# A change to a kernel

A Trainium2 kernel in raw Bass. Each change is traced through the code before it is run; then its result is given, and at the end why.

## The inputs

From the reference program:

~~~python
D_MODEL = 1024
BATCH = 1
SEQ = 1024
DEPTH = 2
DEC_BATCH = 1
DEC_SEQ = 32
PAST_LEN = 1024
CHUNK = 64
Q_BLOCK = 128
N_EVEN = (DEPTH + 1) // 2
N_ODD = DEPTH // 2
MLA_HEADS = 8
MLA_Q_LORA = 256
MLA_KV_LORA = 128
MLA_NOPE = 64
MLA_ROPE = 32
MLA_V = 64
ROPE_THETA = 10000.0
MLA_SCALE = (MLA_NOPE + MLA_ROPE) ** -0.5
SWA_HEADS = 8
SWA_KV_HEADS = 2
SWA_HD = 64
WINDOW = 128
WINDOW_CHUNKS = WINDOW // CHUNK
SWA_SCALE = SWA_HD ** -0.5
DSA_HEADS = 8
DSA_KV_HEADS = 2
DSA_HD = 128
IDX_HEADS = 8
IDX_DIM = 64
TOPK_MAX = 256
DSA_SCALE = DSA_HD ** -0.5
IDX_W_SCALE = (IDX_HEADS * IDX_DIM) ** -0.5
EVEN_IN = MLA_Q_LORA + MLA_KV_LORA + MLA_ROPE + (SWA_HEADS + 2 * SWA_KV_HEADS) * SWA_HD
EVEN_OUT = MLA_HEADS * MLA_V + SWA_HEADS * SWA_HD
ODD_IN = (DSA_HEADS + 2 * DSA_KV_HEADS) * DSA_HD + IDX_HEADS * IDX_DIM + IDX_DIM + IDX_HEADS
ODD_OUT = DSA_HEADS * DSA_HD
D_FF = 2816
CONV_W = 3
REL_BUCKETS = 32
REL_MAX_DIST = 1024
REL_HEADS = 8
LN_EPS = 1e-5
~~~

The reference program's inputs, by name, type and shape:

~~~text
x_prompt: float32 [1, 1024, 1024]
x_sample: float32 [1, 32, 1024]
cache_mla_latent: float32 [1, 1, 1024, 128]
cache_mla_kpe: float32 [1, 1, 1024, 32]
cache_swa_k: float32 [1, 1, 128, 2, 64]
cache_swa_v: float32 [1, 1, 128, 2, 64]
cache_dsa_k: float32 [1, 1, 1024, 2, 128]
cache_dsa_v: float32 [1, 1, 1024, 2, 128]
cache_dsa_idx_k: float32 [1, 1, 1024, 64]
state_ffn_conv: float32 [2, 1, 2, 5632]
c_prompt: float32 [1, 1024]
c_sample: float32 [1, 1024]
rel_bias: float32 [32, 8]
w_ada: float32 [2, 1024, 6144]
b_ada: float32 [2, 6144]
ln_mix_g: float32 [2, 1024]
ln_mix_b: float32 [2, 1024]
ln_ffn_g: float32 [2, 1024]
ln_ffn_b: float32 [2, 1024]
w_in_even: float32 [1, 1024, 1184]
g_q_lora: float32 [1, 256]
g_kv_lora: float32 [1, 128]
w_uq: float32 [1, 256, 768]
w_ukv: float32 [1, 128, 1024]
swa_sinks: float32 [1, 8]
w_out_even: float32 [1, 1024, 1024]
w_in_odd: float32 [1, 1024, 2120]
w_out_odd: float32 [1, 1024, 1024]
ffn_w_in: float32 [2, 1024, 5632]
ffn_conv_w: float32 [2, 3, 5632]
ffn_conv_b: float32 [2, 5632]
ffn_w_out: float32 [2, 2816, 1024]
~~~

## The kernel

This version passes the check below. Parts that the changes do not touch are left out, as marked.

~~~python
from contextlib import ExitStack, contextmanager
import numpy as np
import concourse.bass as bass
from concourse import mybir
F32 = mybir.dt.float32
F32R = mybir.dt.float32r
ALU = mybir.AluOpType
ACT = mybir.ActivationFunctionType
AX = mybir.AxisListType
P = 128
D = 1024
KT = D // P
TP, TS = 1024, 32
N = TP + TS
# ... lines 15 to 38 left out
class Chain:
    def __init__(self, eng, sem):
        self.eng, self.sem, self.n, self.extra = eng, sem, 0, 0
    def link(self, ins, standing=None):
        self.issue(ins)
        self.wait(standing)
# ... lines 45 to 47 left out
    def wait(self, standing=None):
        self.eng.wait_ge(self.sem, self.extra + self.n)
        if standing:
            self.eng.sem_inc(standing, 1)
# ... lines 52 to 78 left out
    def sb(self, name, shape, ctx=None, dtype=F32):
# ... lines 80 to 96 left out
def toeplitz(m, j0, width, rows=P):
    return bass.AP(m.biasd.tensor, REL_BASE - TP + j0,
                   [[REL_LEN - 1, rows], [P * REL_LEN, HEADS], [1, width]])
# ... lines 100 to 108 left out
    S = {n: m.sem(f"down{tag}_{n}") for n in names}
# ... lines 110 to 188 left out
def norm_stage(m, layer, part, split=None, final=False, ahead=()):
    nc, ps = m.nc, m.ps
    tag = f"{layer}{part}"
    names = ("centred", "squared", "summed", "mean", "inv", "root", "chain", "scaled", "shifted", "h_act", "h_dve",
             "hi", "stored")
    S = {n: m.sem(f"ln{tag}_{n}") for n in names}
    base = 48 * (layer + part) + 24 * (1 - part)
    SHARE = 4
    with ExitStack() as c:
        rs = m.sb("rs" + tag, [P, N], c)
        cols = [slice(t * NT, (t + 1) * NT) for t in range(NTOK)]
        with nc.Block() as block:
# ... lines 201 to 262 left out
            def _(dve):
                chain = Chain(dve, S["chain"])
# ... lines 265 to 268 left out
                def inverse(t):
                    dve.wait_ge(S["summed"], t + 1)
                    chain.link(nc.vector.tensor_scalar(rs[:, cols[t]], ps[:, NTOK + t, 0:NT], LN_EPS, None, ALU.add))
# ... lines 272 to 302 left out
def wait(eng, sem, value):
    if not isinstance(value, int) or value > 0:
        eng.wait_ge(sem, value)
# ... lines 306 to 334 left out
def ffn_stage(m, layer, hh, hl, ring, ctx):
# ... lines 336 to 349 left out
    names = ("w_lo", "u_ready", "u_moved", "down_ready", "added", "staged", "tap0", "tap2", "silu",
             "convolved", "gated", "kept", "zeroed", "scaled", "turns", "chain")
    S = {n: m.sem(f"ffn{layer}_{n}") for n in names}
# ... lines 353 to 363 left out
    with nc.Block() as block:
        @block.sync
        def _(sp):
            for kind, j, n, f, tiles, downs in plan.walk():
                def body(r):
                    for b in range(2):
# ... lines 370 to 372 left out
                        wait(sp, S["w_lo"], i - 1)
# ... lines 374 to 386 left out
        def _(pool):
# ... lines 388 to 395 left out
            for item in plan.walk():
                kind, j, n, f, tiles, downs = item
                def body(r):
# ... lines 399 to 410 left out
                    if kind == "up":
# ... lines 412 to 416 left out
                        wait(pool, S["convolved"], at)
                        wait(pool, S["kept"], at)
# ... lines 419 to 425 left out
        def _(pe):
# ... lines 427 to 446 left out
            for kind, j, n, f, tiles, downs in plan.walk():
                def body(r):
# ... lines 449 to 451 left out
                    for b in range(2):
                        i = tiles + 2 * r + b
                        pe.wait_ge(S["w_lo"], i + 1)
                        for t in range(NTOK):
# ... lines 456 to 458 left out
                            if kind == "up":
                                if first and downs and n > 1:
                                    wait(pe, S["added"], downs * KT * NTOK - UNITS + bank + 1)
                                else:
                                    wait(pe, S["u_moved"], (j + r) * UNITS + (bank + 1 - UNITS))
                                mm = product(bank, b, hh, hl, cols, range(KT), range(KT), KT)
                                mm.then_inc(S["u_ready"], 1)
                            else:
                                ups = plan.starts[f + 1] + 1 if f < 3 else FT
                                if first:
                                    if b == 0 and t == 0:
                                        pe.wait_ge(S["gated"], j + n)
                                    wait(pe, S["u_moved"], (ups - 1) * UNITS + bank + 1)
# ... lines 472 to 477 left out
        def _(act):
# ... lines 479 to 481 left out
            for kind, j, n, f, tiles, downs in plan.walk():
                if kind == "down":
                    continue
                def body(r):
# ... lines 486 to 495 left out
                    wait(act, S["gated"], at)
# ... lines 497 to 504 left out
        def _(dve):
            chain = Chain(dve, S["chain"])
# ... lines 507 to 514 left out
            for at_item, (kind, j, n, f, tiles, downs) in enumerate(items):
# ... lines 516 to 523 left out
                def up(r):
# ... lines 525 to 528 left out
                    for tap in (1, 2):
                        for half in (1, 0):
# ... lines 531 to 537 left out
                            else:
                                chain.link(ins)
# ... lines 540 to 546 left out
                    chain.link(nc.vector.tensor_tensor(y[:, 0], y[:, 0], y[:, 1], ALU.mult))
# ... lines 548 to 554 left out
                    chain.link(ins)
# ... lines 556 to 584 left out
                if hi > lo:
                    if hi - lo == 1:
                        body(lo)
                    else:
                        with chain.loop(hi, per, lo) as r:
# ... lines 590 to 619 left out
def attention_stage(m, tag, blocks, kind, q_of, k_of, v_of, dv, rows, out_tile, bias_w=0, bias_of=None,
                    bias_added=None, sink=False, index=None, sels=None, out=None, osb=None):
# ... lines 622 to 624 left out
    names = ("q_staged", "s_ready", "max_ready", "p_ready", "t_ready", "t_moved", "o_ready", "o_moved",
             "inv_ready", "chain", "turns") + ("pchain", "pool_turns") * bool(bias_w) + \
        ("mask_ready", "relu_free", "qi_staged") * bool(index)
    S = {n: m.sem(f"{tag}_{n}") for n in names}
    s_free = S["max_ready"] if bias_w else S["p_ready"]
    vector_moves = not bias_w
    c = ExitStack()
    with c:
# ... lines 633 to 638 left out
        bm = m.sb(tag + "bm", [P, 2, bias_w], c) if bias_w else None
# ... lines 640 to 672 left out
        def slots(eng, p, slot, chain=None, per=0, peel=False):
# ... lines 674 to 679 left out
            if first < 3:
                with chain.loop(3, per, first) if chain else eng.Fori(first, 3) as t:
# ... lines 682 to 695 left out
        def move(eng, p, t, u):
            kb, nq = p["kb"], p["kb"].nq
            if vector_moves:
                wait(eng, S["o_ready"], count(p, t, u) - 1)
# ... lines 700 to 719 left out
        with nc.Block() as block:
            @block.gpsimd
            def _(pool):
                chain = Chain(pool, S["pchain"]) if bias_w else None
# ... lines 724 to 735 left out
                for p in plan:
# ... lines 737 to 739 left out
                    def body(t):
                        for u in range(2):
                            n = count(p, t, u)
                            wait(pool, S["s_ready"], n - 1)
                            if bias_w:
                                wait(pool, s_free, n - 1)
                                bt = bias_of(t + 4 * u, kb)
                                to = bm[0:nq, u, 0:kb.nk]
                                standing = S["pool_turns"]
                                if sel:
                                    if u == 0 and index:
                                        pool.wait_ge(S["mask_ready"], sel.n + 1)
                                    chain.link(nc.gpsimd.tensor_tensor(to, bt, sel.score[0:nq, 0:kb.nk], ALU.add))
                                else:
                                    chain.link(nc.gpsimd.tensor_copy(to, bt), standing)
                                if masked:
                                    chain.link(nc.gpsimd.memset(bm[0:CHUNK, u, kb.nk - CHUNK:kb.nk], NEG), standing)
                            nc.gpsimd.tensor_copy(qst[rows(u), u, 0:nq], q_of(t, u, kb)).then_inc(S["q_staged"], 1)
# ... lines 758 to 761 left out
                    per = 2 * (1 + masked) if bias_w else 0
# ... lines 763 to 765 left out
                    if first < 4:
                        with chain.loop(4, per, int(first)) if chain else pool.Fori(int(first), 4) as t:
                            body(t)
            @block.tensor
            def _(pe):
                def scores(p, t, u):
                    kb, n = p["kb"], count(p, t, u)
                    pe.wait_ge(S["q_staged"], n + 1)
                    wait(pe, s_free, n - 1)
                    s = kb.bank(ps, u)
                    for n0 in range(0, kb.nk, 512):
                        n1 = min(kb.nk, n0 + 512)
                        mm = nc.tensor.matmul(s[:, n0:n1], qst[rows(u), u, 0:kb.nq], k_of(t, u, kb, n0, n1),
                                              start=True, stop=not bias_added)
                        if bias_added:
                            mm = nc.tensor.matmul(s[:, n0:n1], m.ident[0:kb.nq, 0:kb.nq],
                                                  bias_added(t + 4 * u, kb)[:, n0:n1], start=False, stop=True)
                    mm.then_inc(S["s_ready"], 1)
                def transposes(p, t, u):
                    kb, nq = p["kb"], p["kb"].nq
                    pe.wait_ge(S["p_ready"], count(p, t, u) + 1)
                    for g in range(p["G"]):
                        wait(pe, S["t_moved"], t_group(p, t, u) + (g - len(kb.t_banks) + 1))
# ... lines 789 to 792 left out
                def values(p, t, u):
                    kb, nq, n = p["kb"], p["kb"].nq, count(p, t, u)
                    pe.wait_ge(S["t_moved"], t_group(p, t, u) + p["G"])
                    wait(pe, S["o_moved"], n if kb.wide else n - 1)
# ... lines 797 to 800 left out
                def outputs(p, first):
                    kb, nq = p["kb"], p["kb"].nq
                    pe.wait_ge(S["o_moved"], p["pair"] + 8)
                    for g in range(OG):
                        wait(pe, S["t_moved"], first + g - len(kb.t_banks) + 1)
# ... lines 806 to 811 left out
                def index_scores(p, h):
# ... lines 813 to 815 left out
                    for j, (a, b) in enumerate(s.chunks):
                        wait(pe, S["t_moved"], g + j - 1)
                        nc.tensor.matmul(ps[0:nq, 4 + (g + j) % 2, 0:b - a], qist[r, h // 2 % 2, 0:nq],
                                         index["k"][r, k0 + a:k0 + b], start=True, stop=True).then_inc(S["t_ready"], 1)
                def slot(p, t, u):
                    for k, do in ((2, scores), (1, transposes), (0, values)):
                        at = after(p, t, u, k)
                        if at:
                            do(*at)
                    if index:
                        for h in index_heads(p, 2 * t + u):
                            index_scores(p, h)
                scores(plan[0], 0, 0)
                scores(plan[0], 0, 1)
                transposes(plan[0], 0, 0)
                for p in plan:
                    slots(pe, p, lambda t, u: slot(p, t, u))
                    if p["prev"]:
                        outputs(p["prev"], p["O_prev"])
                    slot(p, 3, 0)
                    slot(p, 3, 1)
                outputs(last, last["end"])
            @block.scalar
            def _(act):
                def exps(p, t, u):
                    kb, nq, n = p["kb"], p["kb"].nq, count(p, t, u)
                    act.wait_ge(S["max_ready"], n + 1)
                    wait(act, S["inv_ready"], n - 1)
                    if not bias_w:
                        prev = after(p, t, u, -2)
                        if prev:
                            wait(act, S["t_ready"], t_group(*prev) + prev[0]["G"])
                    src = prob[0:nq, u, 0:kb.nk] if bias_w else kb.bank(ps, u)
                    ins = nc.scalar.activation(prob[0:nq, u, 0:kb.nk], src, ACT.Exp, bias=stat[0:nq, u, 1:2],
                                               accum_out=stat[0:nq, u, 2:3])
                    if sink:
                        ins = nc.scalar.activation(stat[0:nq, u, 4:5], stat[0:nq, u, 5:6], ACT.Exp,
                                                   bias=stat[0:nq, u, 1:2])
                    ins.then_inc(S["p_ready"], 1)
                def normed(p, t, u):
                    kb, nq, n = p["kb"], p["kb"].nq, count(p, t, u)
                    act.wait_ge(S["o_ready"], n + 1)
                    act.wait_ge(S["inv_ready"], n + 1)
                    cols = bass.ds((t + 4 * u) * dv, dv)
                    nc.scalar.activation(osb[0:nq, p["n"] % 2, cols], ps[0:nq, kb.o_banks[u], 0:dv], ACT.Copy,
                                         scale=stat[0:nq, u, 3:4]).then_inc(S["o_moved"], 1)
                def index_relu(p, k):
                    for h in index_heads(p, k - 1):
                        s, g = p["index"], i_group(p, h)
                        nq = s.kb.nq
                        wait(act, S["relu_free"], s.units0 + max(0, h - 1) * s.C)
                        for j, (a, b) in enumerate(s.chunks):
                            act.wait_ge(S["t_ready"], g + j + 1)
                            nc.scalar.activation(relu[0:nq, h % 2, a:b], ps[0:nq, 4 + (g + j) % 2, 0:b - a], ACT.Relu) \
                                .then_inc(S["t_moved"], 1)
                def slot(p, t, u, skip_move=False):
                    if not (vector_moves or skip_move):
                        move(act, p, t, u)
                        if index:
                            index_relu(p, 2 * t + u)
                    for k, do in ((1, exps), (-1, normed)):
                        at = after(p, t, u, k)
                        if at:
                            do(*at)
                exps(plan[0], 0, 0)
                for p in plan:
                    slots(act, p, lambda t, u: slot(p, t, u), peel=True)
                    if not vector_moves:
                        move(act, p, 3, 0)
                        if p["prev"]:
                            outputs_moved(act, p["prev"], p["O_prev"])
                    slot(p, 3, 0, skip_move=True)
                    slot(p, 3, 1)
                normed(last, 3, 1)
                if not vector_moves:
                    outputs_moved(act, last, last["end"])
            @block.vector
            def _(dve):
                chain = Chain(dve, S["chain"])
                def maxima(p, t, u, meanwhile=None):
                    kb, nq, nk, n = p["kb"], p["kb"].nq, p["kb"].nk, count(p, t, u)
                    dve.wait_ge(S["s_ready"], n + 1)
                    s = kb.bank(ps, u)
                    wait(dve, S["p_ready"], n - 1)
                    if sink:
                        chain.issue(nc.vector.tensor_copy(stat[0:nq, u, 5:6], m.sinks[0:nq, bass.ds(t + 4 * u, 1)]))
                    if bias_w:
                        prev = after(p, t, u, -2)
                        if prev:
                            wait(dve, S["t_ready"], t_group(*prev) + prev[0]["G"])
                        dve.sem_inc(S["turns"], 1)
                        chain.issue(nc.vector.tensor_tensor_reduce(
                            out=prob[0:nq, u, 0:nk], in0=s, in1=bm[0:nq, u, 0:nk], scale=1.0,
                            scalar=stat[0:nq, u, 5:6] if sink else m.negs[0:nq],
                            op0=ALU.add, op1=ALU.max, accum_out=stat[0:nq, u, 0:1]))
                        if meanwhile:
                            inverse(*meanwhile)
                        chain.wait()
                        nc.vector.tensor_scalar(stat[0:nq, u, 1:2], stat[0:nq, u, 0:1], -1.0, None, ALU.mult) \
                            .then_inc(S["max_ready"], 1)
                    else:
                        if not kb.sample and not bias_added:
                            chain.link(nc.vector.memset(s[0:CHUNK, nk - CHUNK:nk], NEG))
                        ins = nc.vector.tensor_reduce(stat[0:nq, u, 1:2], s, AX.X, ALU.max, negate=True)
                        if sink:
                            chain.link(ins)
                            ins = nc.vector.scalar_tensor_tensor(stat[0:nq, u, 1:2], stat[0:nq, u, 5:6], -1.0,
                                                                 stat[0:nq, u, 1:2], ALU.mult, ALU.min)
                        ins.then_inc(S["max_ready"], 1)
                def inverse(p, t, u):
                    nq, n = p["kb"].nq, count(p, t, u)
                    dve.wait_ge(S["p_ready"], n + 1)
                    wait(dve, S["o_moved"], n - 1)
                    if sink:
                        chain.link(nc.vector.tensor_tensor(stat[0:nq, u, 2:3], stat[0:nq, u, 2:3],
                                                           stat[0:nq, u, 4:5], ALU.add))
                    nc.vector.reciprocal(stat[0:nq, u, 3:4], stat[0:nq, u, 2:3]).then_inc(S["inv_ready"], 1)
                def select(s, k):
                    sc = s.score[0:s.kb.nq, 0:s.kb.nk]
                    for n in range(2 * k):
                        chain.issue(nc.vector.match_replace(sc, best[0:s.kb.nq], sc, TAKEN) if n % 2 else
                                    nc.vector.max(best[0:s.kb.nq], sc))
                        yield n
                        chain.wait(S["turns"])
                def mask(s):
                    sc = s.score[0:s.kb.nq, 0:s.kb.nk]
                    ins = nc.vector.tensor_scalar(sc, sc, TAKEN / 2, NEG, ALU.is_gt, ALU.mult)
                    if not s.kb.sample:
                        chain.link(ins)
                        ins = nc.vector.memset(s.score[0:CHUNK, s.kb.nk - CHUNK:s.kb.nk], NEG)
                    ins.then_inc(S["mask_ready"], 1)
                def index_sum(p, k, i):
                    s = p["index"]
                    h, j = index_heads(p, k - 1)[i // s.C], i % s.C
                    g, kb, nq, (a, b) = i_group(p, h), s.kb, s.kb.nq, s.chunks[j]
                    if h == j == 0:
                        wait(dve, S["q_staged"], p["pair"])
                    dve.wait_ge(S["t_moved"], g + j + 1)
                    wi = index["w"][0:nq, kb.q0 // P, h:h + 1]
                    sc, src = s.score[0:nq, a:b], relu[0:nq, h % 2, a:b]
                    if h == 0:
                        ins = nc.vector.tensor_scalar(sc, src, wi, None, ALU.mult)
                    else:
                        dve.wait_ge(S["relu_free"], s.units0 + (h - 1) * s.C + j + 1)
                        ins = nc.vector.scalar_tensor_tensor(sc, src, wi, sc, ALU.mult, ALU.add)
                    ins.then_inc(S["relu_free"], 1)
                def summed(s):
                    dve.wait_ge(S["relu_free"], s.units0 + 8 * s.C)
                    if not s.kb.sample:
                        chain.link(nc.vector.memset(s.score[0:CHUNK, s.kb.nk - CHUNK:s.kb.nk], NEG))
                def slot(p, t, u):
                    at = after(p, t, u, 1)
                    if at:
                        maxima(*at, meanwhile=(p, t, u) if bias_w else None)
                    if vector_moves:
                        move(dve, p, t, u)
                        if p["prev"] and isinstance(t, int) and (t, u) == (3, 0):
                            outputs_moved(dve, p["prev"], p["O_prev"])
                    if not (at and bias_w):
                        inverse(p, t, u)
                    if index:
                        k = 2 * t + u
                        pieces = len(index_heads(p, k - 1)) * p["C"]
                        rounds = SEL_ROUNDS[k] if p["select"] and k < 6 else 0
                        early = max(0, pieces - 2 * rounds)
                        for i in range(early):
                            index_sum(p, k, i)
                        if rounds:
                            for n in select(p["select"], rounds):
# ... lines 985 to 992 left out
                for p in plan:
                    per = 3 if sink else 1 if bias_w else int(not p["kb"].sample)
                    slots(dve, p, lambda t, u: slot(p, t, u), chain, 2 * per)
# ... lines 996 to 1001 left out
def entry_stage(m, lat, kpe, cq, rope, qs, ks, vs, R):
    nc, d, ps = m.nc, m.d, m.ps
    with ExitStack() as c:
        CW = 512
# ... lines 1006 to 1013 left out
        rows = m.sb("modrows", [P, 2, CW], c)
# ... lines 1015 to 1026 left out
        S = {n: m.sem(n) for n in names}
# ... lines 1028 to 1049 left out
        with nc.Block() as block:
# ... lines 1051 to 1069 left out
            def _(act):
# ... lines 1071 to 1080 left out
                def chunk(n):
# ... lines 1082 to 1085 left out
                    nc.scalar.activation(rows[at, g % 2], ps[at, UB + n % 2], ACT.Copy).then_inc(S["rowed"], 1)
# ... lines 1087 to 1117 left out
            def _(pe):
# ... lines 1119 to 1136 left out
                def turn(g):
# ... lines 1138 to 1142 left out
                    for j in range(TILES):
                        mm = nc.tensor.matmul(ps[:, 7, P * j:P * (j + 1)], rows[:, g % 2, P * j:P * (j + 1)], m.ident[:],
# ... lines 1145 to 1177 left out
            def _(dve):
                nc.vector.memset(rows[:], 0.0).then_inc(S["rows_zeroed"], 1)
# ... lines 1180 to 1230 left out
def latent_norms(m, lat, kpe, cq, ks, vs, btile, R):
    nc, d, ps = m.nc, m.d, m.ps
    with ExitStack() as c:
        sq = m.sb("sqe", [P, 3, N], c)
        rs = m.sb("rse", [P, 2, N], c)
        S = {n: m.sem("ln_e_" + n) for n in ("squared", "summed", "chain", "inv", "root", "normed", "out", "bias_loaded")}
        with nc.Block() as block:
            @block.sync
            def _(sp):
                sp.dma_start(btile[:], toeplitz(m, TP - P, 256)).then_inc(S["bias_loaded"], 16)
                outs = [(d["kpeT"][:, 0:TP], kpe[R, 0:TP]), (d["kpeT"][:, TP:N], kpe[R, TP + PAST:NKEYS]),
                        (d["swakT"][:, 0:P], ks[:, TP - P:TP]),
                        (d["swakT"][:, P:2 * P], ks[:, TP + TS:SWA_COLS]),
                        (d["swav"][0], vs[:, 7]), (d["swav"][1, 0:P - TS], vs[TS:P, 8]),
                        (d["swav"][1, P - TS:P], vs[0:TS, 9]),
                        (d["latT"][:, 0:TP], lat[:, 0:TP]), (d["latT"][:, TP:N], lat[:, TP + PAST:NKEYS])]
                for i, (to, src) in enumerate(outs):
                    if i == len(outs) - 2:
                        sp.wait_ge(S["normed"], 1)
                    sp.dma_start(to, src).then_inc(S["out"], 16)
                sp.wait_ge(S["out"], 16 * len(outs))
            @block.scalar
            def _(act):
                nc.scalar.activation(sq[:, 2, 0:TP], lat[:, 0:TP], ACT.Square)
                nc.scalar.activation(sq[:, 2, TP:N], lat[:, TP + PAST:NKEYS], ACT.Square).then_inc(S["squared"], 1)
                nc.scalar.activation(sq[:, 0:2], cq[:], ACT.Square).then_inc(S["squared"], 1)
                for i in (1, 0):
                    act.wait_ge(S["inv"], 2 - i)
                    nc.scalar.activation(rs[:, i], rs[:, i], ACT.Sqrt).then_inc(S["root"], 1)
            @block.tensor
            def _(pe):
                for i, srcs in ((1, (2,)), (0, (0, 1))):
                    pe.wait_ge(S["squared"], 2 - i)
                    for t in range(NTOK):
                        for n, j in enumerate(srcs):
                            mm = nc.tensor.matmul(ps[:, i * NTOK + t, 0:NT], m.ones[:], sq[:, j, t * NT:(t + 1) * NT],
                                                  start=n == 0, stop=n == len(srcs) - 1)
                    mm.then_inc(S["summed"], 1)
            @block.vector
            def _(dve):
                chain = Chain(dve, S["chain"])
                chain.link(nc.vector.tensor_scalar(m.gq[:, 0:2], m.gq[:, 0:2], MLA_SCALE, None, ALU.mult))
                for i, factor in ((1, D / 128), (0, D / 256)):
                    dve.wait_ge(S["summed"], 2 - i)
                    for t in range(NTOK):
                        ins = nc.vector.tensor_scalar(rs[:, i, t * NT:(t + 1) * NT], ps[:, i * NTOK + t, 0:NT],
                                                      factor, RMS_EPS, ALU.mult, ALU.add)
                    chain.link(ins)
                    nc.vector.reciprocal(rs[:, i], rs[:, i]).then_inc(S["inv"], 1)
                dve.wait_ge(S["root"], 1)
                for a, b, r0 in ((0, TP, 0), (TP + PAST, NKEYS, TP)):
                    ins = nc.vector.scalar_tensor_tensor(lat[:, a:b], lat[:, a:b], m.gq[:, 2:3],
                                                         rs[:, 1, r0:r0 + b - a], ALU.mult, ALU.mult)
                ins.then_inc(S["normed"], 1)
                dve.wait_ge(S["root"], 2)
                for i in range(2):
                    nc.vector.scalar_tensor_tensor(cq[:, i], cq[:, i], m.gq[:, i:i + 1], rs[:, 0], ALU.mult, ALU.mult)
                dve.wait_ge(S["bias_loaded"], 16)
                nc.vector.memset(btile[0:CHUNK, :, 256 - CHUNK:256], NEG)
                nc.vector.memset(btile[CHUNK:P, :, 0:CHUNK], NEG)
def even_mixer(m):
    d = m.d
    with ExitStack() as outer:
        lat = m.sb("lat", [P, NKEYS], outer)
        kpe = m.sb("kpe", [P, NKEYS], outer)
        cq = m.sb("cq", [P, 2, N], outer)
        rope = m.sb("rope", [P, 2, N], outer)
        R = slice(64, 96)
        with ExitStack() as mid:
            qs = m.sb("qs", [P, 4, N], mid)
            ks = m.sb("ks", [P, SWA_COLS], mid)
            vs = m.sb("vs", [P, 10, P], mid)
            entry_stage(m, lat, kpe, cq, rope, qs, ks, vs, R)
            with ExitStack() as c:
                btile = m.sb("bswa", [P, HEADS, 256], c)
                latent_norms(m, lat, kpe, cq, ks, vs, btile, R)
                blocks = [Keys(b * P, P, [(c0 * P, P, c0) for c0 in range(max(0, b - 1), b + 1)]) for b in range(8)]
                blocks.append(Keys(TP, TS, [(TP, P, 8), (TP + P, TS, 9)], sample=True))
                def rows(u):
                    return slice(64 * u, 64 * u + 64)
                def q_of(t, u, kb):
                    return row(qs[rows(u)], t)[:, kb.q0:kb.q0 + kb.nq]
                def bias_of(h, kb):
                    j0 = 0 if kb.sample or kb.nk == 256 else P
                    return row(btile[0:kb.nq], h)[:, j0:j0 + kb.nk]
# ... lines 1316 to 1322 stand in the diff
            v = m.sb("vmla", [P, 9, 512], c)
            for part in range(2):
                with ExitStack() as cc:
                    rot = m.sb(f"rotq{part}", [P, 2, NT], cc)
                    wq = m.sb("wuq", [P, 2, HEADS, P], cc) if part == 0 else None
                    wkv = m.sb(f"wukv{part}", [P, 2, 512], cc)
                    mla_up(m, part, q, kT, v, wq, wkv, cq, lat, kpe, rope, rot, R)
                if part == 0:
                    blocks = [Keys(b * P, P, [(i * P, P, i) for i in range(b + 1)]) for b in range(8)]
                else:
                    blocks = [Keys(TP, TS, [(i * P, P, i) for i in range(8)] + [(TP, TS, 8)], sample=True, wide=True)]
                attention_stage(m, f"mla{part}", blocks, "mla",
                                lambda t, u, kb: row(q[:], t + 4 * u)[:, kb.q0:kb.q0 + kb.nq],
                                lambda t, u, kb, n0, n1: row(kT[:], t + 4 * u)[:, n0:n1],
                                lambda t, u, i, size: v[0:size, i, bass.ds((t + 4 * u) * 64, 64)],
                                64, lambda u: slice(0, 96), 0, osb=cq)
    with ExitStack() as c:
        down_stage(m, "e", d["woe"], m.hT, 0, 0, c)
def mla_up(m, part, q, kT, v, wq, wkv, cq, lat, kpe, rope, rot, R):
    nc, ps, d = m.nc, m.ps, m.d
    names = ("w_loaded", "q_ready", "q_moved", "q_rot", "chain", "k_ready", "k_moved")
    S = {n: m.sem(f"up{part}_{n}") for n in names}
    l0, nk = (0, TP) if part == 0 else (TP, N)
    chunks = [(a, min(nk, a + 512)) for a in range(0, nk, 512)]
    vt = 8 if part == 0 else 9
    nunits = HEADS * NTOK if part == 0 else 0
    kunits = HEADS * len(chunks)
    with nc.Block() as block:
        @block.sync
        def _(sp):
            sp.dma_start(wkv[:], d["wukv"]).then_inc(S["w_loaded"], 16)
            if part == 0:
                sp.dma_start(wq[:], d["wuq"]).then_inc(S["w_loaded"], 16)
        @block.tensor
        def _(pe):
            pe.wait_ge(S["w_loaded"], 32 if part == 0 else 16)
            def query(n):
                h, t = divmod(n, NTOK)
                cols = slice(t * NT, (t + 1) * NT)
                if n >= 2:
                    pe.wait_ge(S["q_moved"], n - 1)
                    pe.wait_ge(S["q_rot"], n - 1)
                for j, (r, w0, w1) in enumerate(((slice(0, 96), 0, 96), (R, 96, 128))):
                    for k in range(2):
                        mm = nc.tensor.matmul(ps[r, 2 * (n % 2) + j, 0:NT], wq[:, k, h, w0:w1], cq[:, k, cols],
                                              start=k == 0, stop=k == 1)
                mm.then_inc(S["q_ready"], 1)
            def key(n):
                if n >= 4:
                    pe.wait_ge(S["k_moved"], n - 3)
                bank = 4 + n % 4
                if n < kunits:
                    h, ci = divmod(n, len(chunks))
                    a, b = chunks[ci]
                    mm = nc.tensor.matmul(ps[0:64, bank, 0:b - a], wkv[:, 0, 64 * h:64 * h + 64],
                                          lat[:, l0 + a:l0 + b], start=True, stop=True)
                else:
                    i = n - kunits
                    rows = min(P, nk - i * P)
                    mm = nc.tensor.matmul(ps[0:rows, bank, :], lat[:, l0 + i * P:l0 + i * P + rows], wkv[:, 1],
                                          start=True, stop=True)
                mm.then_inc(S["k_ready"], 1)
            for n in range(max(nunits, kunits + vt)):
                if n < nunits:
                    query(n)
                if n < kunits + vt:
                    key(n)
        @block.scalar
        def _(act):
            def query(n):
                h, t = divmod(n, NTOK)
                act.wait_ge(S["q_ready"], n + 1)
                act.wait_ge(S["q_rot"], n + 1)
                nc.scalar.activation(q[0:64, h, t * NT:(t + 1) * NT], ps[0:64, 2 * (n % 2), 0:NT], ACT.Copy) \
                    .then_inc(S["q_moved"], 1)
            def key(n):
                act.wait_ge(S["k_ready"], n + 1)
                bank = 4 + n % 4
                if n < kunits:
                    h, ci = divmod(n, len(chunks))
                    a, b = chunks[ci]
                    ins = nc.scalar.activation(kT[0:64, h, a:b], ps[0:64, bank, 0:b - a], ACT.Copy)
                else:
                    i = n - kunits
                    rows = min(P, nk - i * P)
                    ins = nc.scalar.activation(v[0:rows, i], ps[0:rows, bank, :], ACT.Copy)
# ... lines 1409 to 1418 left out
        def _(dve):
            chain = Chain(dve, S["chain"])
            for n in range(nunits):
# ... lines 1422 to 1425 left out
                chain.link(nc.vector.tensor_tensor(rot[R, 1], ps[R, 2 * (n % 2) + 1, 0:NT], rope[R, 1, cols], ALU.mult))
                nc.vector.tensor_tensor(q[R, h, cols], rot[R, 0], rot[R, 1], ALU.add).then_inc(S["q_rot"], 1)
                dve.wait_ge(S["q_rot"], n + 1)
def odd_mixer(m):
    nc, d = m.nc, m.d
    with ExitStack() as outer:
        qd = m.sb("qd", [P, HEADS, N], outer)
        with ExitStack() as inner:
# ... lines 1434 to 1459 left out
            for part in range(2):
                with ExitStack() as c:
                    bl, cl = m.sem(f"bdsa_loaded{part}"), m.sem(f"dsa_cache_loaded{part}")
                    width, j0, rows = (TP, P, P) if part == 0 else (N, 0, TS)
# ... lines 1464 to 1467 left out
                    with nc.Block() as block:
                        @block.sync
                        def _(sp):
                            sp.dma_start(btile[0:rows, :, 0:width], toeplitz(m, j0, width, rows)).then_inc(bl, 16)
# ... lines 1472 to 1480 left out
                    attention_stage(m, f"dsa{part}", prompt if part == 0 else [sample], "dsa",
# ... lines 1482 to 1484 left out
                                    P, lambda u: slice(0, P), 0, bias_w=TP if part == 0 else N,
                                    bias_of=lambda h, kb: row(btile[0:kb.nq], h)[:, (0 if kb.sample else 7 * P - kb.q0):][:, 0:kb.nk],
# ... lines 1487 to 1489 left out
def odd_values(m, h, wv, loaded, v, wi):
    nc, ps = m.nc, m.ps
    ready, moved = m.sem("v_ready"), m.sem("v_moved")
    with nc.Block() as block:
        @block.tensor
        def _(pe):
            pe.wait_ge(loaded, 16)
            for i in range(9):
                if i >= 4:
                    pe.wait_ge(moved, 2 * (i - 3))
                rows = P if i < 8 else TS
                for k in range(KT):
                    mm = nc.tensor.matmul(ps[0:rows, i % 4, 0:VW], h[:, k, i * P:i * P + rows], wv[:, k],
# ... lines 1503 to 1505 left out
        def _(act):
            for i in range(9):
                rows = P if i < 8 else TS
                act.wait_ge(ready, i + 1)
                nc.scalar.activation(v[0:rows, i], ps[0:rows, i % 4, 0:256], ACT.Copy).then_inc(moved, 1)
                nc.scalar.activation(wi[0:rows, i], ps[0:rows, i % 4, 256:VW], ACT.Copy, scale=IDX_W_SCALE) \
# ... lines 1512 to 1518 left out
        S = {n: m.sem("o_" + n) for n in ("w_hi", "w_lo", "ready", "moved", "c_loaded", "out")}
# ... lines 1520 to 1627 left out
def tiles_of(w, columns):
    w = w[:, columns]
    rows, cols = w.shape
    return np.ascontiguousarray(w.reshape(rows // P, P, cols // P, P).transpose(2, 1, 0, 3))
# ... lines 1632 to 1679 left out
    for k, shape in outs.items():
# ... lines 1681 to 1696 left out
~~~

## The check

Each version is built for the chip and then run in the instruction-level simulator with its race detector on. The run must end, and the outputs must be finite and agree with the reference within bounds. A version can fail by a data race, a semaphore race, a deadlock, NaN or inf, wrong values, a read of memory that it has not written, or a refusal by the build. The simulator fills memory that was never written with NaN and refuses most reads of bytes that still belong to an earlier tile. The race detector takes semaphore waits and drains, with what follows from them, as order. Queue order serves between TensorE's matmuls and transposes, except in the row-tile case below; on another engine it does not order a compute instruction's write after an earlier compute instruction's read, whatever the distance. It also counts as data races, when nothing orders them, two engines on one PSUM bank and 32-partition quadrant, reads included; two matmuls from different row tiles of one tiling mode into one bank and quadrant; and two Pool instructions in which different Q7 cores both read or both write the same 16 partitions, the cores being counted from each operand's start partition. A wait on an engine's compute instruction covers its earlier compute instructions. Most reads of SBUF or PSUM bytes last written under another tensor's name are refused, padding included.

## Change 1, to the kernel above

~~~diff
--- before.py
+++ after.py
@@ -1316,7 +1316,7 @@
                 attention_stage(m, "swa", blocks, "swa", q_of,
                                 lambda t, u, kb, n0, n1: ks[rows(u), kb.tiles[0][0] + n0:kb.tiles[0][0] + n1],
                                 lambda t, u, v, size: vs[0:size, v, 64 * u:64 * u + 64],
-                                64, rows, 4, bias_added=bias_of, sink=True)
+                                64, rows, 4, bias_w=256, bias_of=bias_of, sink=True)
         with ExitStack() as c:
             q = m.sb("qmla", [96, HEADS, N], c)
             kT = m.sb("kmla", [96, HEADS, N], c)
~~~

### Trace

1. The diff has one hunk, in `even_mixer`'s "swa" call. `bias_added=bias_of` goes and `bias_w=256, bias_of=bias_of` comes, with `sink=True` kept. Inside `attention_stage` this:
 - adds `pchain` and `pool_turns`;
 - allocates `bm` as [128, 2, 256] F32, 2 KiB per partition;
 - sets `s_free` to `max_ready`;
 - sets `vector_moves` False;
 - removes the identity matmul from `scores`;
 - sends `maxima` into its `bias_w` branch.

2. PE, `scores`. Block 0 has nk=128 and later prompt blocks nk=256, so there is one matmul per unit. `stop=not bias_added` is now True, so the group opens and closes in that matmul, and `s_ready` rides on it. The next score into the same bank waits `max_ready` at n-1, and that increment comes after the reduce that reads the bank. It closes.

3. Pool, bias staging. Does DVE read `bm` before Pool has written it? Pool runs `chain.link(nc.gpsimd.tensor_copy(to, bt), standing)`, which waits, and then the `qst` copy increments `q_staged`. PE waits `q_staged` n+1 and increments `s_ready`; `maxima` waits `s_ready` n+1. So `bm` is ordered before its read. For unit n, Pool waits `s_free` n-1, meaning unit n-2 (same u) has had its reduce. `bt` and `to` are both SBUF, so no PSUM operand reaches GpSimd. The source `btile` was loaded and masked by `latent_norms` under its own name. `sel` and `masked` are set in omitted lines. A `masked` memset would put `NEG` on rows 0:64 of the last 64 columns, which `btile[0:CHUNK, :, 256 - CHUNK:256]` already holds.

4. DVE chain count. `per = 3 if sink`. In the new branch one unit makes: `chain.issue(tensor_copy)` 1, `chain.issue(tensor_tensor_reduce)` 1, and in `inverse` `chain.link(tensor_tensor)` 1. The total is 3, so two units give 2 * 3 = 6, matching `2 * per`. No stall arises from the count.

5. DVE, neighbours of the reduce. With sink, `maxima` issues:
 `chain.issue(nc.vector.tensor_copy(stat[0:nq, u, 5:6], m.sinks[...]))`
 and next
 `chain.issue(nc.vector.tensor_tensor_reduce(... scalar=stat[0:nq, u, 5:6] if sink else m.negs[0:nq] ...))`.
 The second reads, as a pointer scalar, the four bytes per partition that the first writes. Is there a wait on the copy between them? `link` is `self.issue(ins)` followed by `self.wait(standing)`, so the wait lives in `wait`, and `issue` alone is the form without it. Its body is among the omitted lines, but the split in `link` shows its role.

6. What else stands between? `wait(dve, S["t_ready"], ...)` for unit n-2, absent on the first units, is met by PE work that depends on an older probability tile, not on this copy. `dve.sem_inc(S["turns"], 1)` is a sequencer increment; the Trainium skill's PSUM page says a sequencer instruction waits only for dispatch, not for completion of earlier engine work. The `s_ready` and `p_ready` waits come before the copy. The first `chain.wait()` comes after the reduce has been issued. Nothing closes the gap.

7. Could VectorE's own queue close it? The Trainium skill's VectorE page states that the drain does not make a same-engine read-after-write safe, and gives a per-partition scalar operand read straight after its producer as stale. The old branch differed: its reduce did not read `stat` 5, and `chain.link(ins)` waited before `scalar_tensor_tensor` read that column. The odd call shows no `sink` in its printed arguments, so it would use `m.negs`. First trip: unit 0, u=0, 128 partitions; the same pair recurs in every unit through the 32-row sample.

8. Remaining places. ACT reads `stat` 5 after `max_ready`, which follows `chain.wait()`, so that read is ordered. Rewriting `stat` 5 for unit n waits `p_ready` n-1, covering ACT's read in unit n-2; the previous reduce's read is covered by `chain.wait()`. `prob` is overwritten only after `t_ready` of unit n-2. `inverse` as `meanwhile` touches columns 2 to 4 of the other slot and not the reduce's column 0. The moves now go to ACT, with part of `move` omitted; no printed line shows a fault. Growth of 2 KiB, with no total to be formed.

9. Weighing: the unordered write and read of `stat[.., 5:6]` on VectorE is present on every schedule from the first unit, ahead of any numeric comparison. The forecast is a data race reported on that pair; a stale sink would be only its consequence. The remaining doubt is the unseen body of `issue`.

Verdict before the run: it fails with a data race (chance of passing: 8 in 100).

### Result

The version failed with a data race.

~~~text
RaceCondition: Single-core race (core 0)
READ(t_swastat) without proper synchronization with prior op WRITE(t_swastat) which is DVE instruction #68, but this READ is only synchronized with DVE instructions through #67.
Prior Instruction I-3482 : DVE TensorCopy wait:S[swa_s_ready]>=1 out=[dt.float32@t_swastat_set+5:[[16, 128], [1, 1]]] in=[dt.float32@t_sinks_set:[[8, 128], [1, 1]]]  update:S[swa_chain]++1
Current Instruction I-3484 : DVE TENSOR_TENSOR_REDUCE_ADD_MAX out=[dt.float32@t_swaprob_set:[[512, 128], [1, 128]], dt.float32@t_swastat_set:[[16, 128], [1, 1]]] in=[dt.float32@ps_set:[[4096, 128], [1, 128]], dt.float32@t_swabm_set:[[512, 128], [1, 128]], dt.float32@t_swastat_set+5:[[16, 128], [1, 1]], 1] isa_opcode=174 verify=True op_name=TENSOR_TENSOR_REDUCE_ADD_MAX rd1_en=True subdim=0 shape=CustomDveShape.TTSS imm2=0.0 row=1 perf_max=0 stateful=False 
~~~

## Trying a fix

Steps 5 to 7: I-3482, DVE #68, writes t_swastat+5; I-3484 reads it, ordered only through #67. `link` supplies the wait. Beside it, Pool's 128-partition `bm` copy may overlap the preceding u=1 `qst` copy on partitions 64 to 127, cores 4-7 against 0-3; a `q_staged` wait orders them.

~~~diff
--- before.py
+++ after.py
@@ -744,4 +744,5 @@
                             if bias_w:
                                 wait(pool, s_free, n - 1)
+                                wait(pool, S["q_staged"], n)
                                 bt = bias_of(t + 4 * u, kb)
                                 to = bm[0:nq, u, 0:kb.nk]
@@ -899,5 +900,5 @@
                     wait(dve, S["p_ready"], n - 1)
                     if sink:
-                        chain.issue(nc.vector.tensor_copy(stat[0:nq, u, 5:6], m.sinks[0:nq, bass.ds(t + 4 * u, 1)]))
+                        chain.link(nc.vector.tensor_copy(stat[0:nq, u, 5:6], m.sinks[0:nq, bass.ds(t + 4 * u, 1)]))
                     if bias_w:
                         prev = after(p, t, u, -2)
~~~

The wait in `link` completes the sink copy before the reduce reads it, and the chain count stays 3 per unit. On Pool, `s_ready` n-1 covers only unit n-2, so waiting for n on `q_staged` covers the previous copy; its n increments are all issued earlier, so no deadlock follows. No space is added. The remaining risks are an index expression for n in the loop and left-out lines of the moves now on ACT. Chance of passing: 80 in 100.

The patched version passed the check.

The run confirms the patched version under the check; it was not run on a chip. `link` on the sink copy cures the reported race. The `q_staged` hunk was named by no message and tested by no run alone, so no run proves the Pool hazard in this kernel; left-out lines of the Pool loop may also order that pair. It adds more order than needed: it also stands before u=1 units and in the "dsa" stages, whose `rows` starts at partition 0.

## Why change 1 failed

The deciding rule, from the trace's use of the Trainium skill's VectorE page, is that queue order does not make a same-engine read-after-write safe; a scalar operand needs a completion wait, or a drain, between its writer and its reader. Before the change, `chain.link(ins)` on the reduce stood between the sink copy and VectorE's first read of that column. A chip would likely be harmed too (not run).

The trace in hindsight. Steps 5 to 7 decided it and hold. Step 5 inferred the role of `issue` from `link`, because its body is left out; the message, with the chain increment on the copy and no wait for it before the reduce, settles that doubt. Steps 3 and 8 rested on left-out lines for `sel`, `masked` and `move`; the patched version's pass shows no failure there under the check. Step 3 orders `bm` before its read but does not weigh Pool's own neighbouring copies; no run reported a fault between them. Step 4's count of 3 per unit is untouched by the patch, which adds waits and no increment.

To carry over. When a call newly combines two options of a shared VectorE routine, follow each value from its writer to its readers on that branch, and require a semaphore wait that covers the writer, or a drain, before the first read, even on the same engine.
